# A change to a kernel

A Trainium2 kernel in raw Bass. Each change is traced through the code before it is run; then its result is given, and at the end why.

## The inputs

From the reference program:

~~~python
D_MODEL = 1024
BATCH = 1
SEQ = 256
DEPTH = 2
N_HEADS = 16
HEAD_DIM = D_MODEL // N_HEADS
ROPE_DIM = HEAD_DIM // 4
ROPE_THETA = 500000.0
NSA_KV_HEADS = 4
NSA_GROUP = N_HEADS // NSA_KV_HEADS
CMP_BLOCK = 32
CMP_STRIDE = 16
CMP_HIDDEN = 256
SEL_BLOCK = 64
SEL_TOPK = 16
WINDOW = 512
NSA_Q_CHUNK = 128
NSA_Q_DIM = N_HEADS * HEAD_DIM
NSA_KV_DIM = NSA_KV_HEADS * HEAD_DIM
NSA_IN = NSA_Q_DIM + 6 * NSA_KV_DIM + 3 * N_HEADS
MOBA_BLOCK = 256
MOBA_TOPK = 3
MOBA_Q_CHUNK = 64
D_FF = -(-8 * D_MODEL // (3 * 256)) * 256
ALPHA = (2 * DEPTH) ** 0.25
BETA = (8 * DEPTH) ** -0.25
N_NSA = (DEPTH + 1) // 2
N_MOBA = DEPTH // 2
LN_EPS = 1e-5
LARGE = 1e30
kernel_name = 'hybrid_nsa_moba_deepnorm'
~~~

The reference program's inputs, by name, type and shape:

~~~text
x: float32 [1, 256, 1024]
positions: int32 [1, 256]
nsa_w_in: float32 [1, 1024, 2608]
nsa_w_o: float32 [1, 1024, 1024]
nsa_ck_pos: float32 [1, 32, 64]
nsa_ck_w1: float32 [1, 2048, 256]
nsa_ck_w2: float32 [1, 256, 64]
nsa_cv_pos: float32 [1, 32, 64]
nsa_cv_w1: float32 [1, 2048, 256]
nsa_cv_w2: float32 [1, 256, 64]
moba_w_in: float32 [1, 1024, 3072]
moba_w_o: float32 [1, 1024, 1024]
ffn_wg: float32 [2, 1024, 2816]
ffn_wu: float32 [2, 1024, 2816]
ffn_wd: float32 [2, 2816, 1024]
ln1_g: float32 [2, 1024]
ln1_b: float32 [2, 1024]
ln2_g: float32 [2, 1024]
ln2_b: float32 [2, 1024]
~~~

## The kernel

This version passes the check below. Parts that the changes do not touch are left out, as marked.

~~~python
import math
from contextlib import ExitStack
import numpy as np
import concourse.bass as bass
from concourse import mybir
S = 256
D = 1024
HD = 64
NH = 16
KV = 4
HALF = 2
P = 128
KT = D // P
FF = 2816
FC = 256
NFC = FF // FC
CB = 32
CS = 16
NCMP = (S - CB) // CS + 1
HID = 256
ROPE = HD // 4
THETA = 500000.0
ALPHA = (2 * 2) ** 0.25
EPS = 1e-5
SCALE = HD ** -0.5
NEG = -1e30
UNIT = 2048
RAW = 3
SLOTS = 4
NSA_CHUNKS = 5
MOBA_CHUNKS = 6
U_NSA = 0
U_WO0 = U_NSA + 2 * NSA_CHUNKS
U_FF0 = U_WO0 + 4
U_MOBA = U_FF0 + 3 * NFC
U_WO1 = U_MOBA + 2 * MOBA_CHUNKS
U_FF1 = U_WO1 + 4
UNITS = U_FF1 + 3 * NFC
NSA_JOBS = 16
MOBA_JOBS = 8
JOBS = NSA_JOBS + MOBA_JOBS
def build(nc, x_rows, x_cols, stream, w_gates, w1, w2, cpos, positions, norms, out):
# ... lines 43 to 46 left out
    ALU = mybir.AluOpType
    ACT = mybir.ActivationFunctionType
    AX = mybir.AxisListType
    with ExitStack() as ctx:
        def sb(name, shape, dt=f32):
            return ctx.enter_context(nc.sbuf_tensor(name, shape, dt))
        def sem(name):
            return ctx.enter_context(nc.semaphore(name))
# ... lines 55 to 59 left out
        a_lo = sb("a_lo", [P, HALF, KT, P], f32r)
        kk = sb("kk", [P, 8, S])
        qT = sb("qT", [P, 8, S])
        rows = sb("rows", [P, 2, HALF, 512])
        twice = sb("twice", [P, HALF, 8, 2, HD])
        arena = sb("arena", [P, 8192])
        values = arena[:, 0:2048].rearrange("p (h n) -> p h n", h=HALF)
        probs = arena[:, 3072:4608].rearrange("p (b n) -> p b n", b=2)
        probsT = arena[:, 4608:6144].rearrange("p (b n) -> p b n", b=2)
        silu = arena[:, 6144:6656].rearrange("p (h n) -> p h n", h=HALF)
        h_rows = arena[:, 6656:7168].rearrange("p (h n) -> p h n", h=HALF)
        hid_rep = arena[:, 6656:7168].rearrange("p (m b n) -> p m b n", m=2, b=2)
        e_cmp = arena[:, 7168:7680].rearrange("p (h n c) -> p h n c", h=HALF, c=16)
        e_cmpT = arena[:, 7680:8192].rearrange("p (b h r) -> p b h r", b=2, h=HALF)
        s_cmpT = arena[:, 7680:8192].rearrange("p (b h r) -> p b h r", b=2, h=HALF)
        w1_sb = arena[:, :].rearrange("p (a j n) -> p a j n", a=2, n=HID)
        gain = rows[:, :, :, :].rearrange("p b h n -> p b (h n)")
        h_hi = sb("h_hi", [P, HALF, 2, P], f32r)
        h_lo = sb("h_lo", [P, HALF, 2, P], f32r)
        last_hi = sb("last_hi", [P, HALF, 2, P], f32r)
        last_lo = sb("last_lo", [P, HALF, 2, P], f32r)
        blocks_mem = sb("blocks_mem", [P, 2 * CS * KV * NCMP])
        blocks = blocks_mem[:, :].rearrange("p (t j g n) -> p t j g n", t=2, j=CS, g=KV)
        hid_rows = sb("hid_rows", [P, HID])
        hidT = sb("hidT", [P, 2, 2, KV, 16])
        w2k_sb = sb("w2k_sb", [P, 2, 2, HD])
        w2v_sb = sb("w2v_sb", [P, 2, HD])
        wg_raw = sb("wg_raw", [P, KT, 48])
        wg_hi = sb("wg_hi", [P, KT, 48], f32r)
        wg_lo = sb("wg_lo", [P, KT, 48], f32r)
        cpos_sb = sb("cpos_sb", [P, 2, CS])
        kcz = sb("kcz", [P, KV, 2, 16])
        vcz = blocks_mem[:, 0:1024].rearrange("p (b n d) -> p b n d", b=2, d=HD)
        cmp_stat = sb("cmp_stat", [P, 4, HALF * NH])
        gates = sb("gates", [P, HALF, NH, 3])
        neg_max = sb("neg_max", [P, JOBS, HALF, 2])
        sums = sb("sums", [P, JOBS, HALF, 2])
        coef = sb("coef", [P, JOBS, HALF, 2])
        pos_i = sb("pos_i", [P, HALF], i32)
        pos_f = sb("pos_f", [P, HALF])
        inv = sb("inv", [P, 16])
        phase = sb("phase", [P, 2, 16])
        ang = sb("ang", [P, 3, HALF, 16])
        cos2 = sb("cos2", [P, HALF, 16])
        sin2 = sb("sin2", [P, HALF, 16])
        turn = sb("turn", [P, 2, HALF, 8, 16])
        ident = sb("ident", [P, P])
        ident_b = sb("ident_b", [P, P], bf16)
        causal = sb("causal", [P, 2, P], bf16)
        cmp_mask = sb("cmp_mask", [P, HALF, 16])
        row_ok = sb("row_ok", [P, HALF])
        own_head = sb("own_head", [P, 8])
        bn = sb("bn", [P, 2, 6])
        mean_var = sb("mean_var", [P, 4, HALF, 2])
        var_eps = sb("var_eps", [P, 4, HALF])
        rstd = sb("rstd", [P, 4, HALF])
        minus_half = sb("minus_half", [P, 1])
        warm_in = sb("warm_in", [P, 256], bf16)
        ps = ctx.enter_context(nc.psum_tensor("ps", [P, 8, 512], f32))
        raw_in = [sem(f"raw_in{s}") for s in range(RAW)]
        hi_ready = sem("hi_ready")
        lo_ready = sem("lo_ready")
        w_used = sem("w_used")
        xT_in = [sem(f"xT_in{q}") for q in range(4)]
        piece_in = [sem(f"piece_in{n}") for n in range(3)]
        piece_hi = sem("piece_hi")
        piece_lo = sem("piece_lo")
        warm_in_ready = sem("warm_in_ready")
        warm = sem("warm")
        x_in = sem("x_in")
        small_in = sem("small_in")
        w1_in = sem("w1_in")
        gain_in = sem("gain_in")
        consts = sem("consts")
        a_hi_ready = sem("a_hi_ready")
        a_lo_ready = sem("a_lo_ready")
        wg_hi_ready = sem("wg_hi_ready")
        wg_lo_ready = sem("wg_lo_ready")
        evac = sem("evac")
        roped = sem("roped")
        twice_ready = sem("twice_ready")
        turned = sem("turned")
        set_a = sem("set_a")
        set_v = sem("set_v")
        angles_ready = sem("angles_ready")
        sincos_ready = sem("sincos_ready")
        hid_done = sem("hid_done")
        hid_rows_ready = sem("hid_rows_ready")
        hidT_done = sem("hidT_done")
        hid_ready = sem("hid_ready")
        rep_ready = sem("rep_ready")
        kv_cmp_done = sem("kv_cmp_done")
        kv_cmp_ready = sem("kv_cmp_ready")
        gates_done = sem("gates_done")
        gates_ready = sem("gates_ready")
        gatesT_done = sem("gatesT_done")
        gatesT_ready = sem("gatesT_ready")
        s_cmpT_done = sem("s_cmpT_done")
        s_cmpT_ready = sem("s_cmpT_ready")
        s_cmp_done = sem("s_cmp_done")
        s_cmp_ready = sem("s_cmp_ready")
        e_cmp_ready = sem("e_cmp_ready")
        e_cmp_scaled = sem("e_cmp_scaled")
# ... lines 163 to 189 left out
        SMALL = 6
        A_X, A_O0, A_N0, A_N1, A_O1 = 4, 12, 16, 20, 28
        KC, VC, Q0, Q1, KS, KW, MQ0, MQ1, MK0, MK1 = range(10)
        X_QUARTERS = ((0, 0), (1, 0), (0, 1), (1, 1))
        def nsa_job(i):
            t, branch = i // 2, i % 2
            s = branch * KV + t // 2
            return t, s, (64 * s, 64 * s), branch == 0, branch == 1
        def moba_job(i):
            return i, i, (128 * i, 128 * i + 64), True, True
        NSA = dict(jobs=NSA_JOBS, job=nsa_job, j0=0, a0=A_X, u=U_WO0)
        MOBA = dict(jobs=MOBA_JOBS, job=moba_job, j0=NSA_JOBS, a0=A_N1, u=U_WO1)
        MOBA_BANKS = [0, 2, 0, 2, 6, 6]
        CHUNK_BANKS = ((3, 1), (0, 3))
        AT_ONCE = 4
        TURN_UNITS = 3 * AT_ONCE
        SUM_BANK = [(2, 3, 0, 1), (4, 5, 6, 7)] * 2
        TURN_BANK = [(4, 5, 6, 7), (0, 1, 4, 5)] * 2
        PIECES = (((0, 1), (1, 2), (2, 4)), ((0, 2), (2, 4)))
        WARM_UP = 25
        def open_piece(u, n):
            return 2 * u + n
        def last_piece(u, n):
            return n == len(PIECES[u]) - 1
        acc_flat = ps[:, :, :].rearrange("p b n -> p (b n)")
        x_cols_raw = twice[:, :, :, :, :].rearrange("p h g t d -> p h (g t d)")
        def x_quarter(of, q):
            half, part = X_QUARTERS[q]
            return of[:, half, 512 * part:512 * (part + 1)]
# ... lines 219 to 221 left out
        hT_ps = ps[:, 2, :].rearrange("p (h t r) -> p h t r", h=HALF, t=2)
        def s_bank(b, h):
            return 2 * (1 - b) + h
        def out_ps(t):
            return ps[:, 6 + t % 2, 0:S].rearrange("p (h r) -> p h r", h=HALF)
        win_ps = ps[:, 2:4, :].rearrange("p b (t r) -> p (b t) r", r=S)
        def set_target(k, lo, hi):
            if k in (Q0, Q1, MQ0, MQ1):
                i = k % 2 if k >= MQ0 else k - Q0
                return qT[lo:hi, 4 * i:4 * i + 4, :]
            i = (k - KS) if k < MQ0 else k - MK0
            return kk[lo:hi, 4 * i:4 * i + 4, :]
        @block.sync
        def _(sp):
            def load_x(q):
                sp.dma_start(x_quarter(x_cols_raw, q), x_quarter(x_cols, q)).then_inc(xT_in[q], 16)
            def load_piece(u, n):
                k0, k1 = PIECES[u][n]
                at = slice(512 * k0, 512 * k1)
                landed = raw_in[u] if last_piece(u, n) else piece_in[open_piece(u, n)]
                sp.dma_start(raw[:, u, at], stream[u, :, at]).then_inc(landed, 16)
            load_x(0)
            load_x(1)
            load_piece(0, 2)
            load_x(2)
            load_piece(1, 0)
            load_x(3)
            load_piece(1, 1)
            sp.dma_start(raw[:, 2, :], stream[2]).then_inc(raw_in[2], 16)
            sp.dma_start(pos_i[:, :], positions).then_inc(small_in, 16)
            sp.dma_start(wg_raw[:, :, :], w_gates).then_inc(small_in, 16)
            sp.dma_start(cpos_sb[:, :, :], cpos).then_inc(small_in, 16)
            sp.dma_start(w2k_sb[:, :, 0, :], w2[:, 0, :, :]).then_inc(small_in, 16)
            sp.dma_start(w2k_sb[:, :, 1, :], w2[:, 0, :, :]).then_inc(small_in, 16)
            sp.dma_start(w2v_sb[:, :, :], w2[:, 1, :, :]).then_inc(small_in, 16)
            with sp.Fori(1, UNITS // RAW) as t:
                for s in range(RAW):
                    sp.wait_ge(lo_ready, (t - 1) * RAW + s + 1)
                    unit = stream[bass.ds(t * RAW + s, 1), :, :].rearrange("a p n -> (a p) n")
                    sp.dma_start(raw[:, s, :], unit).then_inc(raw_in[s], 16)
            for part in range(4):
                sp.wait_ge(x_ready, 12 + part + 1)
                half, at = part // 2, slice(512 * (part % 2), 512 * (part % 2 + 1))
                sp.dma_start(out[half, :, at], x[:, half, at]).then_inc(stored, 16)
            sp.wait_ge(stored, 16 * 4)
        @block.gpsimd
        def _(gp):
            steps = [0]
            def link(ins):
                steps[0] += 1
                ins.then_inc(g_step, 1)
                gp.wait_ge(g_step, steps[0])
            nc.gpsimd.memset(minus_half[:, :], -0.5).then_inc(warm, 1)
            freqs = np.power(np.float32(THETA), -np.arange(0, ROPE, 2, dtype=np.float32) / np.float32(ROPE))
            for j in range(ROPE // 2):
                nc.gpsimd.memset(inv[:, j:j + 1], float(freqs[j]))
                nc.gpsimd.memset(inv[:, 8 + j:9 + j], float(freqs[j]))
            nc.gpsimd.memset(phase[:, :, 0:8], 0.0)
            nc.gpsimd.memset(phase[:, 0, 8:16], 0.25)
            nc.gpsimd.memset(phase[:, 1, 8:16], math.pi / 2)
            nc.gpsimd.memset(row_ok[:, :], 1.0)
            nc.gpsimd.memset(own_head[:, :], 1.0)
            nc.gpsimd.memset(causal[:, :, :], 0.0)
            nc.gpsimd.memset(cmp_mask[:, :, :], 0.0)
            nc.gpsimd.memset(hidT[:, :, :, :, :], 0.0)
            nc.gpsimd.memset(kcz[:, :, :, :], 0.0)
            nc.gpsimd.memset(hid_rows[:, :], 0.0)
            nc.gpsimd.memset(ident_b[:, :], 0.0)
            link(nc.gpsimd.memset(ident[:, :], 0.0))
            for m in (ident, ident_b):
                nc.gpsimd.affine_select(out=m[:, :], in_=m[:, :], compare_op=ALU.not_equal, fill=1.0, base=0,
                                        pattern=[[-1, P]], channel_multiplier=1)
            nc.gpsimd.affine_select(out=causal[:, :, :], in_=causal[:, :, :], compare_op=ALU.is_ge, fill=NEG,
                                    base=0, pattern=[[0, 2], [-1, P]], channel_multiplier=1)
            nc.gpsimd.affine_select(out=cmp_mask[:, :, :], in_=cmp_mask[:, :, :], compare_op=ALU.is_ge, fill=NEG,
                                    base=1 - CB, pattern=[[P, HALF], [-CS, 16]], channel_multiplier=1)
            nc.gpsimd.affine_select(out=row_ok[:, :], in_=row_ok[:, :], compare_op=ALU.is_ge, fill=0.0,
                                    base=1 - CB, pattern=[[P, HALF]], channel_multiplier=1)
            link(nc.gpsimd.affine_select(out=own_head[:, :], in_=own_head[:, :], compare_op=ALU.is_ge, fill=0.0,
                                         base=0, pattern=[[-16, 8]], channel_multiplier=1))
            nc.gpsimd.affine_select(out=own_head[:, :], in_=own_head[:, :], compare_op=ALU.is_ge, fill=0.0,
                                    base=15, pattern=[[16, 8]], channel_multiplier=-1).then_inc(consts, 1)
            def load_gain(l):
                gp.dma_start(gain[:, 0, :], norms[l, 0:1, :].to_broadcast([P, D])).then_inc(gain_in, 16)
                gp.dma_start(gain[:, 1, :], norms[l, 1:2, :].to_broadcast([P, D])).then_inc(gain_in, 16)
            def roots(l):
                for half in range(HALF):
                    gp.wait_ge(var_ready, 2 * l + half + 1)
                    nc.gpsimd.tensor_tensor(rstd[:, l, half:half + 1], var_eps[:, l, half:half + 1],
                                            minus_half[:, :], ALU.pow).then_inc(rstd_ready, 1)
            def rows_done(sets, doubled):
                gp.wait_ge(turned, sets)
                gp.wait_ge(twice_ready, doubled)
            rows_done(Q1 + 1, 2)
            load_gain(0)
            roots(0)
            gp.wait_ge(x_ready, 4)
            load_gain(1)
            roots(1)
            rows_done(MK1 + 1, 2)
            load_gain(2)
            roots(2)
            gp.wait_ge(x_ready, 12)
            load_gain(3)
            roots(3)
        @block.scalar
        def _(act):
            units = [0]
            def copy(dst, src, scale=1.0):
                return nc.scalar.activation(dst, src, ACT.Copy, scale=scale)
            def round_unit(u, later=0):
                act.wait_ge(raw_in[u % RAW], 16 * TURN_UNITS // RAW * later + 16 * (u // RAW + 1))
                if u >= SLOTS:
                    act.wait_ge(w_used, TURN_UNITS * later + (u - SLOTS + 1))
                copy(w_hi[:, u % SLOTS, :], raw[:, u % RAW, :]).then_inc(hi_ready, 1)
            def round_to(end):
                for u in range(units[0], end):
                    round_unit(u)
                units[0] = max(units[0], end)
            def write_twice(b, lo, hi):
                for t in range(2):
                    last = copy(twice[:, :, lo:hi, t, :],
                                rows[:, b, :, HD * lo:HD * hi].rearrange("p h (g d) -> p h g d", d=HD))
                return last
            def copy_set(k):
                act.wait_ge(turned, k + 1)
                copy(set_target(k, 0, HD), (win_ps if k == KW else set_ps)[0:HD]).then_inc(set_a, 1)
            for n in range(2):
                at = slice(512 * n, 512 * (n + 1))
                act.dma_start(raw[:, 0, at], stream[0, :, at]).then_inc(piece_in[n], 16)
            act.wait_ge(warm, 1)
            copy(cmp_stat[:, 3, 0:1], minus_half[:, :])
            def x_hi(q):
                act.wait_ge(xT_in[q], 16)
                copy(x_quarter(a_hi_flat, q), x_quarter(x_cols_raw, q)).then_inc(a_hi_ready, 1)
            def part_hi(u, n):
                k0, k1 = PIECES[u][n]
                at = slice(512 * k0, 512 * k1)
                if last_piece(u, n):
                    act.wait_ge(raw_in[u], 16)
                else:
                    act.wait_ge(piece_in[open_piece(u, n)], 16)
                copy(w_hi[:, u, at], raw[:, u, at]).then_inc(hi_ready if last_piece(u, n) else piece_hi, 1)
# ... lines 365 to 377 left out
            def load_w1(piece):
                at = slice(CS // 2 * (piece % 2), CS // 2 * (piece % 2 + 1))
                act.dma_start(w1_sb[:, piece // 2, at], w1[:, piece // 2, at]).then_inc(w1_in, 16)
            load_w1(0)
# ... lines 382 to 411 left out
            for kv in range(2):
                at = slice(HD * kv, HD * kv + KV * NCMP)
                last = nc.scalar.activation(hid_rows[at, :], ps[at, 6, 0:HID], ACT.Gelu_apprx_tanh)
            last.then_inc(hid_rows_ready, 1)
# ... lines 416 to 433 left out
            def attend(jobs, job, j0, a0, u, evacuate_values):
                def exp(i):
# ... lines 436 to 439 left out
                    for half in range(HALF):
                        keys = P * (half + 1)
                        for h in range(2):
                            at = 2 * P * half + h * keys
                            last = nc.scalar.activation(probs[:, b, at:at + keys],
                                                        ps[:, s_bank(b, h), P * half:P * half + keys], ACT.Exp,
                                                        bias=neg_max[:, j0 + i, half, h:h + 1],
                                                        accum_out=sums[:, j0 + i, half, h:h + 1])
                    last.then_inc(p_ready, 1)
                def outputs_hi(i):
                    act.wait_ge(pv_done, j0 + i + 1)
                    t = job(i)[0]
                    copy(a_hi[:, :, t, :], out_ps(t)).then_inc(a_hi_ready, 1)
# ... lines 453 to 470 left out
            def norm_hi(l, u):
                round_to(u + 2 if l % 2 == 0 else u + 3)
                for half in range(HALF):
                    for part in range(2):
                        act.wait_ge(xT_done, 4 * l + 2 * half + part + 1)
                        copy(a_hi[:, half, 4 * part:4 * part + 4, :],
                             ps[:, TURN_BANK[l][2 * half + part], :].rearrange("p (k r) -> p k r", k=4)
                             ).then_inc(a_hi_ready, 1)
                    if half == 0:
                        round_to(u + 4)
            def ffn(u0, c0):
                def silu_of(c, whole):
                    act.wait_ge(w_used, whole)
                    nc.scalar.activation(silu[:, :, :], ps[:, 0:2, 0:FC], ACT.Silu).then_inc(silu_ready, 1)
                def silu_half(half, bank):
                    return nc.scalar.activation(silu[:, half, :], ps[:, bank, 0:FC], ACT.Silu)
                def hidden_hi(c, hi=h_hi):
                    act.wait_ge(hT_done, c0 + c + 1)
                    copy(hi[:, :, :, :], hT_ps).then_inc(h_hi_ready, 1)
# ... lines 490 to 516 left out
            def nsa_values():
                act.wait_ge(w_used, U_WO0)
                copy(values[:, :, 0:512], ps[:, 6:8, :]).then_inc(evac, 1)
            def moba_values(n):
                act.wait_ge(w_used, U_MOBA + 2 * (4 + n) + 2)
                copy(values[:, :, 512 * n:512 * (n + 1)], ps[:, 6:8, :]).then_inc(evac, 1)
# ... lines 523 to 545 left out
        def _(dve):
            steps = [0]
            units = [0]
            def link(ins):
                steps[0] += 1
                ins.then_inc(v_step, 1)
                dve.wait_ge(v_step, steps[0])
            def step(ins):
                steps[0] += 1
                ins.then_inc(v_step, 1)
                return steps[0]
            def minus(dst, a, b):
                return nc.vector.tensor_tensor(dst, a, b, ALU.subtract)
            def rest_of_unit(u, later=0):
                dve.wait_ge(hi_ready, TURN_UNITS * later + (u + 1))
                minus(w_lo[:, u % SLOTS, :], raw[:, u % RAW, :], w_hi[:, u % SLOTS, :].bitcast(f32)).then_inc(lo_ready, 1)
            def rest_to(end):
                for u in range(units[0], end):
                    rest_of_unit(u)
                units[0] = max(units[0], end)
            def rotate(b, chunks, count, heads):
                dve.wait_ge(evac, chunks)
                r = rows[:, b, :, 0:heads * HD].rearrange("p h (n d) -> p h n d", d=HD)
                t, u = turn[:, 0, :, 0:heads, :], turn[:, 1, :, 0:heads, :]
                def wide(table, lo, hi):
                    return table[:, :, lo:hi].unsqueeze(2).to_broadcast([P, HALF, heads, hi - lo])
                nc.vector.tensor_tensor(t, r[:, :, :, 0:16], wide(cos2, 0, 16), ALU.mult)
                nc.vector.tensor_tensor(u[:, :, :, 0:8], r[:, :, :, 8:16], wide(sin2, 0, 8), ALU.mult)
                link(nc.vector.tensor_tensor(u[:, :, :, 8:16], r[:, :, :, 0:8], wide(sin2, 8, 16), ALU.mult))
                nc.vector.tensor_tensor(r[:, :, :, 0:16], t, u, ALU.add).then_inc(roped, 1)
                dve.wait_ge(roped, count)
            def copy_set(k):
                dve.wait_ge(turned, k + 1)
                nc.vector.tensor_copy(set_target(k, HD, P), (win_ps if k == KW else set_ps)[HD:P]).then_inc(set_v, 1)
            def x_lo(q):
                dve.wait_ge(a_hi_ready, q + 1)
                minus(x_quarter(a_lo_flat, q), x_quarter(x_cols_raw, q),
                      x_quarter(a_hi_flat, q).bitcast(f32)).then_inc(a_lo_ready, 1)
            def part_lo(u, n):
                k0, k1 = PIECES[u][n]
                at = slice(512 * k0, 512 * k1)
                if last_piece(u, n):
                    dve.wait_ge(hi_ready, u + 1)
                else:
                    dve.wait_ge(piece_hi, open_piece(u, n) + 1)
                minus(w_lo[:, u, at], raw[:, u, at],
                      w_hi[:, u, at].bitcast(f32)).then_inc(lo_ready if last_piece(u, n) else piece_lo, 1)
            nc.vector.memset(warm_in[:, :], 1.0).then_inc(warm_in_ready, 1)
            x_lo(0)
            part_lo(0, 0)
# ... lines 596 to 605 left out
            dve.wait_ge(consts, 1)
            link(nc.vector.tensor_copy(pos_f[:, :], pos_i[:, :]))
            link(nc.vector.tensor_tensor(ang[:, 0], pos_f[:, :].unsqueeze(2).to_broadcast([P, HALF, 16]),
                                         inv[:, :].unsqueeze(1).to_broadcast([P, HALF, 16]), ALU.mult))
            link(nc.vector.scalar_tensor_tensor(ang[:, 1], ang[:, 0], 1.0 / (2 * math.pi),
                                                phase[:, 0:1, :].to_broadcast([P, HALF, 16]), ALU.mult, ALU.add))
            ROUND = 1.5 * 2.0 ** 23
            link(nc.vector.tensor_scalar(ang[:, 1], ang[:, 1], ROUND, None, ALU.add))
            link(nc.vector.tensor_scalar(ang[:, 1], ang[:, 1], ROUND, None, ALU.subtract))
            C1 = 6.28125
            C2 = float(np.floor((2 * math.pi - C1) * 2 ** 20) / 2 ** 20)
            C3 = 2 * math.pi - C1 - C2
            for part in (C1, C2, C3):
                link(nc.vector.scalar_tensor_tensor(ang[:, 0], ang[:, 1], -part, ang[:, 0], ALU.mult, ALU.add))
            link(nc.vector.tensor_tensor(ang[:, 0], ang[:, 0], phase[:, 1:2, :].to_broadcast([P, HALF, 16]), ALU.add))
            LIMIT = 3.1415925
            nc.vector.tensor_scalar(ang[:, 1], ang[:, 0], LIMIT, -LIMIT, ALU.min, ALU.max).then_inc(angles_ready, 1)
# ... lines 623 to 628 left out
            nc.vector.tensor_scalar(sin2[:, :, 0:8], ang[:, 2, :, 0:8], -1.0, None, ALU.mult)
            link(nc.vector.tensor_copy(sin2[:, :, 8:16], ang[:, 2, :, 0:8]))
            rotate(0, 1, 1, KV)
            rest_to(5)
            for kv, k in ((0, KC), (1, VC)):
                dve.wait_ge(turned, k + 1)
                for part in range(2):
                    lo = HD * part
                    src = ps[lo:lo + HD, 4 + 2 * kv:6 + 2 * kv, :].rearrange("p b (g n j) -> p j (b g) n", n=16, j=CS)
                    last = nc.vector.tensor_tensor(
                        blocks[lo:lo + HD, kv, :, :, :], src[:, :, :, part:part + NCMP],
# ... lines 640 to 668 left out
            dve.wait_ge(s_cmp_done, 1)
            link(nc.vector.tensor_tensor(
                e_cmp[:, :, :, :], ps[:, 1, :].rearrange("p (h n c) -> p h n c", h=HALF, c=16),
                cmp_mask[:, :, :].unsqueeze(2).to_broadcast([P, HALF, NH, 16]), ALU.add))
            rotate(1, 4, 4, 8)
            link(nc.vector.tensor_reduce(cmp_stat[:, 0, :].rearrange("p (h n) -> p h n", h=HALF), e_cmp, AX.X, ALU.max))
            minus(e_cmp, e_cmp, cmp_stat[:, 0, :].rearrange("p (h n) -> p h n", h=HALF).unsqueeze(3)
                  .to_broadcast([P, HALF, NH, 16])).then_inc(s_cmp_ready, 1)
            dve.wait_ge(e_cmp_ready, 1)
            link(nc.vector.tensor_reduce(cmp_stat[:, 1, :].rearrange("p (h n) -> p h n", h=HALF), e_cmp, AX.X, ALU.add))
            link(nc.vector.reciprocal(cmp_stat[:, 2, :], cmp_stat[:, 1, :]))
            dve.wait_ge(gates_ready, 1)
            by_head = cmp_stat[:, 2:4, :].rearrange("p s (h n) -> p s h n", h=HALF)
            link(nc.vector.tensor_tensor(by_head[:, 1], by_head[:, 0], gates[:, :, :, 0], ALU.mult))
            link(nc.vector.tensor_tensor(by_head[:, 0], by_head[:, 1],
                                         row_ok[:, :].unsqueeze(2).to_broadcast([P, HALF, NH]), ALU.mult))
            nc.vector.tensor_tensor(e_cmp[:, :, :, :], e_cmp[:, :, :, :], by_head[:, 0].unsqueeze(3).to_broadcast([P, HALF, NH, 16]),
# ... lines 686 to 688 left out
            def attend(jobs, job, j0, a0, u):
                def row_maxima(i):
                    b = i % 2
                    dve.wait_ge(s_ready, j0 + i + 1)
                    for half in range(HALF):
                        keys = P * (half + 1)
                        last = nc.vector.tensor_reduce(
                            neg_max[:, j0 + i, half, :],
                            ps[:, s_bank(b, 0):s_bank(b, 1) + 1, P * half:P * half + keys], AX.X, ALU.max, negate=True)
                    last.then_inc(max_ready, 1)
                def scale_probs(i):
                    dve.wait_ge(p_ready, j0 + i + 1)
                    link(nc.vector.reciprocal(coef[:, j0 + i, :, :], sums[:, j0 + i, :, :]))
                    for half in range(HALF):
                        keys = P * (half + 1)
                        for h in range(2):
                            at = slice(2 * P * half + h * keys, 2 * P * half + (h + 1) * keys)
                            one_over_sum = coef[:, j0 + i, half, h:h + 1]
                            if j0 == 0:
# ... lines 708 to 714 left out
                def outputs_lo(i):
                    t = job(i)[0]
                    dve.wait_ge(a_hi_ready, a0 + t + 1)
                    minus(a_lo[:, :, t, :], out_ps(t), a_hi[:, :, t, :].bitcast(f32)).then_inc(a_lo_ready, 1)
# ... lines 719 to 738 left out
            def norm(l, u, a0):
                def quarter_sums(half, part):
                    if half == 1 and (part == 1 or l % 2 == 0):
                        dve.wait_ge(w_used, u - 1 + part)
                    else:
                        dve.wait_ge(sums_done, 5 * (l // 2) + 2 * (l % 2) + 2 * half + part + 1)
                def add_residual(half, part):
                    at = slice(512 * part, 512 * (part + 1))
                    quarter_sums(half, part)
                    return step(nc.vector.scalar_tensor_tensor(x[:, half, at], x[:, half, at], ALPHA,
                                                               ps[:, SUM_BANK[l][2 * half + part], :], ALU.mult, ALU.add))
                def quarter_statistics(half, part):
                    dve.wait_ge(v_step, add_residual(half, part))
                    return step(nc.vector.bn_stats(bn[:, part, :], x[:, half, 512 * part:512 * (part + 1)]))
                def last_quarter_statistics(half):
                    dve.wait_ge(v_step, quarter_statistics(half, 1))
                    aggregated = step(nc.vector.bn_aggr(mean_var[:, l, half, :], bn[:, :, :].rearrange("p a b -> p (a b)")))
                    dve.wait_ge(v_step, aggregated)
                    nc.vector.tensor_scalar(var_eps[:, l, half:half + 1], mean_var[:, l, half, 1:2],
                                            EPS, None, ALU.add).then_inc(var_ready, 1)
                def finish(half):
                    for part in range(2):
                        at = slice(512 * part, 512 * (part + 1))
                        last = step(nc.vector.scalar_tensor_tensor(x[:, half, at], x[:, half, at], mean_var[:, l, half, 0:1],
                                                                   gain[:, 0, at], ALU.subtract, ALU.mult))
                    dve.wait_ge(rstd_ready, 2 * l + half + 1)
                    dve.wait_ge(v_step, last)
                    for part in range(2):
                        at = slice(512 * part, 512 * (part + 1))
                        nc.vector.scalar_tensor_tensor(x[:, half, at], x[:, half, at], rstd[:, l, half:half + 1],
                                                       gain[:, 1, at], ALU.mult, ALU.add).then_inc(x_ready, 1)
                def columns_lo(half, part):
                    dve.wait_ge(a_hi_ready, a0 + 2 * half + part + 1)
                    minus(a_lo[:, half, 4 * part:4 * part + 4, :],
                          ps[:, TURN_BANK[l][2 * half + part], :].rearrange("p (k r) -> p k r", k=4),
                          a_hi[:, half, 4 * part:4 * part + 4, :].bitcast(f32)).then_inc(a_lo_ready, 1)
# ... lines 775 to 794 left out
                def hidden(c):
                    dve.wait_ge(silu_ready, c0 + c + 1)
                    nc.vector.tensor_tensor(h_rows[:, :, :], silu[:, :, :], ps[:, 0:2, FC:2 * FC],
                                            ALU.mult).then_inc(h_ready, 1)
                def hidden_lo(c, hi=h_hi, lo=h_lo):
                    dve.wait_ge(h_hi_ready, c0 + c + 1)
                    minus(lo[:, :, :, :], hT_ps, hi[:, :, :, :].bitcast(f32)).then_inc(h_lo_ready, 1)
                def hidden_half(half, bank):
                    return nc.vector.tensor_tensor(h_rows[:, half, :], silu[:, half, :], ps[:, bank, FC:2 * FC], ALU.mult)
# ... lines 804 to 847 left out
            norm(3, UNITS, None)
        @block.tensor
        def _(pe):
            def product(dst, hi, lo, m_hi, m_lo, start, stop):
                nc.tensor.matmul(dst, hi, m_hi, start=start, stop=False)
                nc.tensor.matmul(dst, hi, m_lo, start=False, stop=False)
                return nc.tensor.matmul(dst, lo, m_hi, start=False, stop=stop)
            def rows_by_weights(u, unit, half, bank, tiles=range(4)):
                s = u % SLOTS
                for k in tiles:
                    at = slice(512 * k, 512 * (k + 1))
                    kt = 4 * unit + k
                    last = product(ps[:, bank, :], a_hi[:, half, kt, :], a_lo[:, half, kt, :],
                                   w_hi[:, s, at], w_lo[:, s, at], start=kt == 0, stop=kt == KT - 1)
                return last
            def one_unit(u, unit, banks, halves=(0, 1), count=None):
                pe.wait_ge(lo_ready, (u if count is None else count) + unit + 1)
                for half in halves:
                    last = rows_by_weights(u + unit, unit, half, banks[half])
                if 1 in halves:
                    last.then_inc(w_used, 1)
            def chunk(u, banks, count=None):
                for unit in range(2):
                    one_unit(u, unit, banks, count=count)
            def turn_x(l, half):
                for part in range(2):
                    pe.wait_ge(x_ready, 4 * l + 2 * half + part + 1)
                    for k in range(4 * part, 4 * part + 4):
                        at = 512 * TURN_BANK[l][2 * half] + P * k
                        last = nc.tensor.transpose(acc_flat[:, at:at + P], x[:, half, P * k:P * (k + 1)], ident[:, :])
                    last.then_inc(xT_done, 1)
            def first_chunk(u, ready, l, banks, next_bank):
# ... lines 880 to 894 left out
            def set_free(k):
                if k > Q0:
                    pe.wait_ge(set_a, k - 2)
                pe.wait_ge(set_v, k)
            def turn_rows(k, b):
                for t in range(4):
                    for half in range(HALF):
                        last = nc.tensor.transpose(set_ps[:, t, P * half:P * (half + 1)],
                                                   rows[:, b, half, P * t:P * (t + 1)], ident[:, :])
                last.then_inc(turned, 1)
            def turn_twice(g0, dst):
                for g in range(KV):
                    for half in range(HALF):
                        last = nc.tensor.transpose(dst[:, g, P * half:P * (half + 1)],
                                                   twice[:, half, g0 + g, :, :].rearrange("p t d -> p (t d)"), ident[:, :])
                last.then_inc(turned, 1)
            pe.wait_ge(warm_in_ready, 1)
            for _ in range(WARM_UP):
                nc.tensor.matmul(ps[:, 7, 0:256], warm_in[:, 0:P], warm_in[:, :], start=True, stop=True)
            for u in range(2):
                for n, (k0, k1) in enumerate(PIECES[u]):
# ... lines 916 to 941 left out
            for half in range(HALF):
                last = nc.tensor.transpose(ps[:, 7, 48 * half:48 * (half + 1)], hid_rows[0:48, P * half:P * (half + 1)],
                                           ident[0:48, 0:48])
            last.then_inc(gates_done, 1)
            one_unit(4, 1, (0, 1))
            pe.wait_ge(w1_in, 16 * 4)
            for j in range(CS):
                for kv in range(2):
                    last = nc.tensor.matmul(ps[HD * kv:HD * kv + KV * NCMP, 6, 0:HID],
                                            blocks[:, kv, j, :, :].rearrange("p g n -> p (g n)"), w1_sb[:, kv, j, :],
                                            start=j == 0, stop=j == CS - 1)
# ... lines 953 to 959 left out
            for m in range(2):
                last = nc.tensor.transpose(ps[:, 6, HID + P * m:HID + P * (m + 1)],
                                           hid_rows[:, P * m:P * (m + 1)], ident[:, :])
            last.then_inc(hidT_done, 1)
            one_unit(6, 0, (2, 3), halves=(1,))
            pe.wait_ge(rep_ready, 1)
            pe.wait_ge(evac, 3)
            for m in range(2):
                nc.tensor.matmul(ps[:, 1, 0:64], w2k_sb[:, m, :, :].rearrange("p t d -> p (t d)"),
                                 hidT[:, m, 0, :, :].rearrange("p g n -> p (g n)"), start=m == 0, stop=m == 1)
            for hb in range(2):
                for m in range(2):
                    last = nc.tensor.matmul(ps[:, 1, 64 * (hb + 1):64 * (hb + 2)], hid_rep[:, m, hb, :], w2v_sb[:, m, :],
                                            start=m == 0, stop=m == 1)
            last.then_inc(kv_cmp_done, 1)
            one_unit(6, 1, (2, 3), halves=(0,))
            pe.wait_ge(set_a, 2)
            pe.wait_ge(set_v, Q1 + 1)
            pe.wait_ge(kv_cmp_ready, 1)
            for t in range(8):
                on, at = 32 * (t % 4), S * (t // 4)
                last = nc.tensor.matmul(ps[on:on + 32, 0, at:at + S], kcz[:, t // 2, :, :].rearrange("p t n -> p (t n)"),
                                        qT[:, t, :], start=True, stop=True)
            last.then_inc(s_cmpT_done, 1)
            one_unit(6, 1, (2, 3), halves=(1,))
            pe.wait_ge(s_cmpT_ready, 1)
            for half in range(HALF):
                for b in range(2):
                    at = 256 * half + P * b
                    last = nc.tensor.transpose(ps[:, 1, at:at + P], s_cmpT[:, b, half, :], ident[:, :])
            last.then_inc(s_cmp_done, 1)
            pe.wait_ge(gates_ready, 1)
            one_unit(8, 0, (6, 7))
            pe.wait_ge(twice_ready, 2)
            turn_twice(0, set_ps)
            pe.wait_ge(evac, 4)
            turn_twice(4, win_ps)
            def scores(job, j0, i):
                q, k = job(i)[:2]
                b = i % 2
                if j0 + i >= 2:
                    pe.wait_ge(p_ready, j0 + i - 1)
                for half in range(HALF):
                    keys = P * (half + 1)
                    for h in range(2):
                        on = slice(HD * h, HD * (h + 1))
                        nc.tensor.matmul(ps[:, s_bank(b, h), P * half:P * half + keys], qT[on, q, P * half:P * (half + 1)],
                                         kk[on, k, 0:keys], start=half == 0, stop=False)
                for h in range(2):
                    diagonal = ps[:, s_bank(b, h), :].rearrange("p (c k) -> p c k", k=S)[:, :, 0:P]
                    last = nc.tensor.matmul(diagonal, ident_b[:, :], causal[:, :, :], start=False, stop=True)
                last.then_inc(s_ready, 1)
            def turn_probs(i_all):
                b = i_all % 2
                pe.wait_ge(p_scaled, i_all + 1)
                if i_all > 0:
                    pe.wait_ge(pT_ready_a, i_all)
                    pe.wait_ge(pT_ready_v, i_all)
                for h in range(2):
                    for half in range(HALF):
                        at = 256 * half + h * P * (half + 1)
                        nc.tensor.transpose(acc_flat[:, 2048 + P * (2 * h + half):2048 + P * (2 * h + half + 1)],
                                            probs[:, b, at:at + P], ident[:, :])
                for h in range(2):
                    at = 256 + h * S + P
                    last = nc.tensor.transpose(acc_flat[:, 2560 + P * h:2560 + P * (h + 1)], probs[:, b, at:at + P], ident[:, :])
                last.then_inc(pT_done, 1)
            def weigh_values(job, j0, i, a0):
                t, _, cols, first, last_one = job(i)
                b = i % 2
                pe.wait_ge(pT_ready_a, j0 + i + 1)
                pe.wait_ge(pT_ready_v, j0 + i + 1)
                if t >= 2 and first:
                    pe.wait_ge(a_lo_ready, a0 + t - 1)
                dst = ps[:, 6 + t % 2, 0:S]
                if j0 == 0 and first:
                    nc.tensor.matmul(dst, vcz[:, t // 4, 2 * (t % 4):2 * (t % 4) + 2, :].rearrange("p n d -> p (n d)"),
                                     e_cmpT[:, t // 4, :, :].rearrange("p h r -> p (h r)"), start=True, stop=False)
                for h in range(2):
                    nc.tensor.matmul(dst[HD * h:HD * (h + 1)], values[:, 0, cols[h]:cols[h] + HD],
                                     probsT[:, b, S * h:S * (h + 1)], start=j0 > 0, stop=False)
                for h in range(2):
                    last = nc.tensor.matmul(dst[HD * h:HD * (h + 1), P:S], values[:, 1, cols[h]:cols[h] + HD],
                                            probsT[:, b, 512 + P * h:512 + P * (h + 1)], start=False, stop=last_one)
                last.then_inc(pv_done, 1)
            def attend(jobs, job, j0, a0, u):
                for i in range(jobs):
                    if i + 2 < jobs:
                        scores(job, j0, i + 2)
                    else:
                        c = i - (jobs - 2)
                        if c == 0:
                            pe.wait_ge(a_lo_ready, a0 + 4)
                            pe.wait_ge(p_ready, j0 + jobs - 1)
                        pe.wait_ge(lo_ready, u + c + 1)
                        rows_by_weights(u + c, 0, 0, SUM_BANK[0][c])
# ... lines 1056 to 1063 left out
            def output_weights(u, a0, l):
                for unit in range(2, 4):
                    pe.wait_ge(lo_ready, u + unit + 1)
                    pe.wait_ge(a_lo_ready, a0 + 7)
                    rows_by_weights(u + unit, 1, 0, SUM_BANK[l][unit - 2], tiles=range(3))
                    pe.wait_ge(a_lo_ready, a0 + 8)
                    rows_by_weights(u + unit, 1, 0, SUM_BANK[l][unit - 2], tiles=range(3, 4)).then_inc(sums_done, 1)
                for unit in range(4):
                    if unit == 2:
                        turn_x(l, 0)
                    rows_by_weights(u + unit, unit // 2, 1, SUM_BANK[l][2 + unit % 2]).then_inc(w_used, 1)
            def ffn(u0, c0, ready, l):
                def down_part(s, half, k, hi, lo, start, stop, c):
                    at = slice(1024 * k + 512 * c, 1024 * k + 512 * (c + 1))
                    return product(ps[:, 4 + 2 * half + c, :], hi[:, half, k, :], lo[:, half, k, :],
                                   w_hi[:, s, at], w_lo[:, s, at], start=start, stop=stop)
                def down(s, start):
                    for half in range(HALF):
                        for k in range(2):
                            for c in range(2):
                                last = down_part(s, half, k, h_hi, h_lo, start and k == 0, False, c)
                    last.then_inc(w_used, 1)
                def turn_hidden(c):
                    pe.wait_ge(h_ready, c0 + c + 1)
                    for half in range(HALF):
                        for t in range(2):
                            last = nc.tensor.transpose(hT_ps[:, half, t, :], h_rows[:, half, P * t:P * (t + 1)], ident[:, :])
                    last.then_inc(hT_done, 1)
                def step(c, at, later):
                    chunk(at - 1, (0, 1), count=later + (at - 1))
                    pe.wait_ge(h_lo_ready, c0 + c)
                    pe.wait_ge(lo_ready, later + (at + 2))
                    down((at + 1) % SLOTS, False)
                    turn_hidden(c)
                first_chunk(u0, ready, l, CHUNK_BANKS[0], CHUNK_BANKS[1][0])
# ... lines 1099 to 1106 left out
                pe.wait_ge(lo_ready, u0 + 5)
                down((u0 + 4) % SLOTS, True)
                turn_hidden(1)
                with pe.Fori(0, (NFC - 3) // AT_ONCE) as t:
# ... lines 1111 to 1117 left out
                for cols in range(2):
                    down_part(s_before, 0, 0, h_hi, h_lo, False, False, cols)
                turn_hidden(c)
                for cols in range(2):
                    down_part(s_before, 0, 1, h_hi, h_lo, False, False, cols)
                pe.wait_ge(h_lo_ready, c0 + NFC)
                pe.wait_ge(lo_ready, u0 + 3 * NFC)
                for cols in range(2):
                    for k in range(2):
                        last = down_part(s_last, 0, k, last_hi, last_lo, False, k == 1, cols)
                    last.then_inc(sums_done, 1)
                for k in range(2):
                    for cols in range(2):
                        last = down_part(s_before, 1, k, h_hi, h_lo, False, False, cols)
                last.then_inc(w_used, 1)
                for cols in range(2):
                    if cols == 1 and l + 1 < 3:
                        turn_x(l + 1, 0)
                    for k in range(2):
                        last = down_part(s_last, 1, k, last_hi, last_lo, False, k == 1, cols)
                    last.then_inc(sums_done if cols == 0 else w_used, 1)
            one_unit(8, 1, (6, 7), halves=(0,))
            pe.wait_ge(e_cmp_scaled, 1)
            for hb in range(2):
                for half in range(HALF):
                    at = P * (2 * hb + half)
                    last = nc.tensor.transpose(ps[:, 1, at:at + P],
                                               e_cmp[:, half, 8 * hb:8 * hb + 8, :].rearrange("p n c -> p (n c)"), ident[:, :])
            last.then_inc(e_cmpT_done, 1)
            pe.wait_ge(set_a, KW - 1)
# ... lines 1148 to 1177 left out
def _unit(block):
    return block.reshape(-1, P, block.shape[-1]).transpose(1, 0, 2).reshape(P, -1)
def _columns(w, lo, hi):
    return [_unit(w[512 * i:512 * (i + 1), lo:hi]) for i in range(2)]
def _output(w):
    cols = [_columns(w, 512 * c, 512 * (c + 1)) for c in range(2)]
    return [cols[c][tiles] for tiles in range(2) for c in range(2)]
def _network(wg, wu, wd):
    units = []
    for c in range(NFC):
        at = slice(FC * c, FC * (c + 1))
        units += _columns(np.concatenate([wg[:, at], wu[:, at]], axis=1), 0, 2 * FC)
        if c > 0:
            units.append(_unit(wd[FC * (c - 1):FC * c]))
    units.append(_unit(wd[FC * (NFC - 1):]))
    return units
def kernel(x, positions, nsa_w_in, nsa_w_o, nsa_ck_pos, nsa_ck_w1, nsa_ck_w2, nsa_cv_pos, nsa_cv_w1, nsa_cv_w2,
# ... lines 1195 to 1198 left out
    w_in, w_moba = a["nsa_w_in"][0], a["moba_w_in"][0]
    kv = NH * HD
    part = [w_in[:, kv + 256 * i:kv + 256 * (i + 1)] for i in range(6)]
    chunks = [np.concatenate([part[0], part[1]], axis=1), w_in[:, 0:512], w_in[:, 512:1024],
# ... lines 1203 to 1210 left out
    def halves(w):
        return w.reshape(2, CS, HD, -1).transpose(0, 2, 1, 3).reshape(P, CS, -1)
    rows = a["x"][0].reshape(HALF, P, D)
    arrays = {
        "x_rows": rows.transpose(1, 0, 2),
        "x_cols": rows.reshape(HALF, P, KT, P).transpose(3, 0, 2, 1).reshape(P, HALF, KT * P),
        "stream": np.stack(units),
        "w_gates": w_in[:, kv + 6 * KV * HD:].reshape(KT, P, 3 * NH).transpose(1, 0, 2),
        "w1": np.stack([halves(a["nsa_ck_w1"][0]), halves(a["nsa_cv_w1"][0])], axis=1),
        "w2": np.stack([a[n][0].reshape(2, P, HD).transpose(1, 0, 2) for n in ("nsa_ck_w2", "nsa_cv_w2")], axis=1),
        "cpos": np.stack([a[n][0].reshape(2, CS, HD).transpose(0, 2, 1).reshape(P, CS)
                          for n in ("nsa_ck_pos", "nsa_cv_pos")], axis=1),
        "positions": a["positions"][0].reshape(HALF, P).transpose(1, 0),
        "norms": np.stack([np.stack([a[f"ln{i}_{p}"][l] for p in "gb"]) for l in range(2) for i in (1, 2)]),
    }
    nc = bacc.Bacc("TRN2", target_bir_lowering=False, num_devices=1)
    ins = {}
    for name, value in arrays.items():
        arrays[name] = np.ascontiguousarray(value)
        ins[name] = nc.dram_tensor(name, arrays[name].shape, mybir.dt.from_np(arrays[name].dtype),
                                   kind="ExternalInput").ap()
    out = nc.dram_tensor("out", [HALF, P, D], mybir.dt.float32, kind="ExternalOutput").ap()
# ... lines 1233 to 1237 left out
~~~

## The check

Each version is built for the chip and then run in the instruction-level simulator with its race detector on. The run must end, and the outputs must be finite and agree with the reference within bounds. A version can fail by a data race, a semaphore race, a deadlock, NaN or inf, wrong values, a read of memory that it has not written, or a refusal by the build. The simulator fills memory that was never written with NaN and refuses most reads of bytes that still belong to an earlier tile.

## Change 1, to the kernel above

~~~diff
--- before.py
+++ after.py
@@ -104,8 +104,8 @@
         sin2 = sb("sin2", [P, HALF, 16])
         turn = sb("turn", [P, 2, HALF, 8, 16])
         ident = sb("ident", [P, P])
-        ident_b = sb("ident_b", [P, P], bf16)
-        causal = sb("causal", [P, 2, P], bf16)
+        ident_b = sb("ident_b", [P, 2, P], bf16)
+        causal = sb("causal", [P, 2, 2, P], bf16)
         cmp_mask = sb("cmp_mask", [P, HALF, 16])
         row_ok = sb("row_ok", [P, HALF])
         own_head = sb("own_head", [P, 8])
@@ -281,18 +281,23 @@
             nc.gpsimd.memset(phase[:, 1, 8:16], math.pi / 2)
             nc.gpsimd.memset(row_ok[:, :], 1.0)
             nc.gpsimd.memset(own_head[:, :], 1.0)
-            nc.gpsimd.memset(causal[:, :, :], 0.0)
+            nc.gpsimd.memset(causal[:, :, :, :], 0.0)
             nc.gpsimd.memset(cmp_mask[:, :, :], 0.0)
             nc.gpsimd.memset(hidT[:, :, :, :, :], 0.0)
             nc.gpsimd.memset(kcz[:, :, :, :], 0.0)
             nc.gpsimd.memset(hid_rows[:, :], 0.0)
-            nc.gpsimd.memset(ident_b[:, :], 0.0)
+            nc.gpsimd.memset(ident_b[:, :, :], 0.0)
             link(nc.gpsimd.memset(ident[:, :], 0.0))
-            for m in (ident, ident_b):
-                nc.gpsimd.affine_select(out=m[:, :], in_=m[:, :], compare_op=ALU.not_equal, fill=1.0, base=0,
-                                        pattern=[[-1, P]], channel_multiplier=1)
-            nc.gpsimd.affine_select(out=causal[:, :, :], in_=causal[:, :, :], compare_op=ALU.is_ge, fill=NEG,
-                                    base=0, pattern=[[0, 2], [-1, P]], channel_multiplier=1)
+            nc.gpsimd.affine_select(out=ident[:, :], in_=ident[:, :], compare_op=ALU.not_equal, fill=1.0, base=0,
+                                    pattern=[[-1, P]], channel_multiplier=1)
+            for h in range(2):
+                on = slice(HD * h, HD * (h + 1))
+                nc.gpsimd.affine_select(out=ident_b[on, :, :], in_=ident_b[on, :, :], compare_op=ALU.not_equal, fill=1.0,
+                                        base=0, pattern=[[HD, 2], [-1, P]], channel_multiplier=1)
+            for h in range(2):
+                on = slice(HD * h, HD * (h + 1))
+                nc.gpsimd.affine_select(out=causal[on, :, :, :], in_=causal[on, :, :, :], compare_op=ALU.is_ge, fill=NEG,
+                                        base=0, pattern=[[HD, 2], [0, 2], [-1, P]], channel_multiplier=1)
             nc.gpsimd.affine_select(out=cmp_mask[:, :, :], in_=cmp_mask[:, :, :], compare_op=ALU.is_ge, fill=NEG,
                                     base=1 - CB, pattern=[[P, HALF], [-CS, 16]], channel_multiplier=1)
             nc.gpsimd.affine_select(out=row_ok[:, :], in_=row_ok[:, :], compare_op=ALU.is_ge, fill=0.0,
@@ -1005,9 +1010,11 @@
                         on = slice(HD * h, HD * (h + 1))
                         nc.tensor.matmul(ps[:, s_bank(b, h), P * half:P * half + keys], qT[on, q, P * half:P * (half + 1)],
                                          kk[on, k, 0:keys], start=half == 0, stop=False)
-                for h in range(2):
-                    diagonal = ps[:, s_bank(b, h), :].rearrange("p (c k) -> p c k", k=S)[:, :, 0:P]
-                    last = nc.tensor.matmul(diagonal, ident_b[:, :], causal[:, :, :], start=False, stop=True)
+                for n in range(2):
+                    for h in range(2):
+                        on = slice(HD * h, HD * (h + 1))
+                        diagonal = ps[:, s_bank(b, h), :].rearrange("p (c k) -> p c k", k=S)[:, :, 0:P]
+                        last = nc.tensor.matmul(diagonal, ident_b[on, n, :], causal[on, n, :, :], start=False, stop=n == 1)
                 last.then_inc(s_ready, 1)
             def turn_probs(i_all):
                 b = i_all % 2
~~~

### Trace

1. The diff, hunk by hunk.
 - Tiles: `ident_b` goes from [P, P] to [P, 2, P] bf16; `causal` goes from [P, 2, P] to [P, 2, 2, P] bf16.
 - GpSimd memsets: both take the new ranks.
 - GpSimd selects: the loop over `(ident, ident_b)` becomes one select for `ident`, two for `ident_b` on partitions 0-63 and 64-127, and two for `causal` on the same halves.
 - PE `scores`: two K=128 mask matmuls become four K=64 ones, over n and h, into `s_bank(b, h)`. `last.then_inc(s_ready, 1)` stays.

2. Space. Growth is 256 + 512 = 768 B per partition. The declarations at lines 55-59 are left out; used names and shapes imply `x` 8192, `raw` 24576, `w_hi` 32768, `w_lo` 32768, `a_hi` 8192, or 106496 B.
 - `a_lo`, `kk`, `qT`, `rows`, `twice` are 8192 each: 147456. `arena` 32768: 180224. Four `h_*`/`last_*` tiles 8192: 188416. `blocks_mem` 7680: 196096.
 - `hid_rows` 1024, `hidT` 1024, `w2k_sb` 1024, `w2v_sb` 512: 199680. Three `wg_*` 4608: 204288. `cpos_sb` 128, `kcz` 512, `cmp_stat` 512, `gates` 384: 205824.
 - `neg_max`, `sums`, `coef` 1152: 206976. `pos_i`, `pos_f` 16, `inv` 64, `phase` 128, `ang` 384, `cos2` and `sin2` 256, `turn` 2048: 209872. `ident` 512: 210384.
 - New `ident_b` 512 and `causal` 1024: 211920. `cmp_mask` 128, `row_ok` 8, `own_head` 32, `bn` 48, `mean_var` 64, `var_eps` 32, `rstd` 32, `minus_half` 4, `warm_in` 512 make 860: 212780.

3. Is 212780 within the limit? The Trainium skill's SBUF page gives 224 KiB less 16 KiB scratch, about 208 KiB, or 212992 B. That leaves 212 B. Rounding small tiles to 32 B adds 24 each for `pos_i`, `pos_f` and `row_ok`, 16 for `bn` and 28 for `minus_half`: 116 B, total 212896, still 96 B below. The sum fits on the inferred declarations. A coarser alignment or a small builder reserve could break it, and neither is printed. This remains a residual risk.

4. What do the `ident_b` selects write? The condition value is 64n + p - k, with p counted inside the operand, and equality is filled with 1. For n=0, p=0 the one is at k=0; n=0, p=63 gives k=63; n=1, p=0 gives k=64; n=1, p=63 gives k=127. Both partition halves hold the same pair of blocks.
 If p were the absolute partition, half h=1 would have n=0 at k=64..127 and no one at all for n=1, and head 1's mask would be wrong. The old selects all start at partition 0 and do not settle it. The Trainium skill does not say how the select counts. Its description of an operand as a start address with a channel count fits counting from the operand's start, but does not prove it.

5. What does `causal` hold under the same count? Keep 0 where 64n + p - k >= 0, otherwise `NEG`. The pattern `[[HD, 2], [0, 2], [-1, P]]` matches free shape [2, 2, 128]. Row (n, p) is mask row 64n + p, repeated for the two query halves. For n=1, p=0, keys 0..64 stay 0 and 65..127 are `NEG`. This is the old row 64.

6. Is the product unchanged? For n, out[m, :] = sum over p of `ident_b[on, n, m]` times `causal[on, n]`. n=0 gives rows 0..63 their mask and adds zero to rows 64..127; n=1 does the reverse. Terms 0 * -1e30 are zero, because `NEG` is finite in bf16. The sum over both n equals the old K=128 product for each h.

7. Shapes and legality. Stationary is [64, 128] and moving is [64, 2, 128], 256 columns, both bf16 and both starting at partition 64h. Output is 128 partitions by 2 x 128 fp32, in one bank. The GpSimd operands are SBUF and have at most three free dims. A row start of 0 or 64 is a legal row tile, the same as the QK product's `on`.

8. Accumulation bits. In bank `s_bank(b, h)`, half 0 has `start=True` on columns 0:128 and clears the bank. Half 1 writes 128:384 with `start=False` onto cleared bits and so overwrites. `diagonal` covers 0:128 and 256:384, all written, so n=0 adds and n=1 adds. M is 128 in each, so every quadrant is covered. `stop=n == 1` closes each bank's group once.

9. Can row tiles collide in a bank? The PSUM page of the Trainium skill warns that two row tiles must not write one bank at once. Row tile 0-63 writes `s_bank(b, 0)`, both in QK and in the mask; 64-127 writes `s_bank(b, 1)`. For b=0 these are banks 2 and 3; for b=1, banks 0 and 1. No bank sees two row tiles within `scores`. Neighbouring `turn_probs` goes to banks 4 and 5 with full rows, and full-row matmuls share rows with either tile.

10. Does one increment cover four matmuls? The last is n=1, h=1; the n=1, h=0 matmul is on another row tile and may overlap it. The Trainium skill's TensorE page says matmuls complete in program order across tiles and that one increment on the last tile's matmul is sound. So `dve.wait_ge(s_ready, j0 + i + 1)` covers both banks. Job 0 raises it to 1, NSA job 15 to 16, the last MoBA job to 24, the same counts as before.

11. Reuse of the banks: scores i=2 waits `p_ready` >= 1, so exp of job 0 has left banks 2 and 3; job 23 waits for 22. The new matmuls sit behind that wait.

12. Who writes the constants? The memsets of `ident_b` and `causal` precede `link(nc.gpsimd.memset(ident...))` on GpSimd. Each core works through its own 16 partitions in order, so every select follows its own partitions' memset. The two halves are disjoint. The `own_head` link and `consts` come after all the selects. `steps` still counts two links here. PE's own wait on `consts` is in omitted lines, but `scores` follows `gates_ready`, `s_cmp` and `e_cmp` traffic; DVE printed `dve.wait_ge(consts, 1)` before building the cos/sin tables that `rotate` uses, and `qT` comes from rotated rows. The constants are therefore complete before any score.

13. Weighing. No race, changed count or missing write was found. The riskiest new access is `ident_b[on, n, :]` at partition 64, closed by the select on `ident_b[on, :, :]` with pattern `[[HD, 2], [-1, P]]` if the channel counts from the operand's start. The bank question is closed by `s_bank(b, h)` being paired with `on`. The remaining risks are a refusal for space, with 96 to 212 B to spare, and then wrong values from absolute channel counting. The forecast is a pass.

Verdict before the run: it passes the check (chance of passing: 73 in 100).

### Result

The version was refused by the build.

~~~text
AssertionError: ran out of SBUF while allocating tensor warm_in (dt.bfloat16[128, 256]); need 512B, have 476B (base=228868, top=229344)
  line 1240, in kernel: build(nc, ins["x_rows"], ins["x_cols"], ins["stream"], ins["w_gates"],
  line 117, in build: warm_in = sb("warm_in", [P, 256], bf16)
  line 52, in sb: return ctx.enter_context(nc.sbuf_tensor(name, shape, dt))
~~~

## Trying a fix

The message says that `warm_in` needs 512 B per partition and has 476: top 229344 minus base 228868. The allocator is 36 B short. Step 3 found 212 B left from inferred sizes and took that for a fit; the allocator's own base and top overrule it, the difference likely lying in left-out declarations or a reserve. Change 1 added 256 B to `ident_b` and 512 B to `causal`, so the old version had less than 768 B to spare after `warm_in`. A repair must save at least 36 B while keeping the four K=64 products. The two blocks of `ident_b` are shifts of one diagonal, so a 192-column tile, read as two overlapping windows, serves both and saves 128 B. All its readers are printed, whereas shrinking `warm_in` might meet one in left-out lines.

~~~diff
--- before.py
+++ after.py
@@ -105,5 +105,5 @@
         turn = sb("turn", [P, 2, HALF, 8, 16])
         ident = sb("ident", [P, P])
-        ident_b = sb("ident_b", [P, 2, P], bf16)
+        ident_b = sb("ident_b", [P, HD + P], bf16)
         causal = sb("causal", [P, 2, 2, P], bf16)
         cmp_mask = sb("cmp_mask", [P, HALF, 16])
@@ -287,5 +287,5 @@
             nc.gpsimd.memset(kcz[:, :, :, :], 0.0)
             nc.gpsimd.memset(hid_rows[:, :], 0.0)
-            nc.gpsimd.memset(ident_b[:, :, :], 0.0)
+            nc.gpsimd.memset(ident_b[:, :], 0.0)
             link(nc.gpsimd.memset(ident[:, :], 0.0))
             nc.gpsimd.affine_select(out=ident[:, :], in_=ident[:, :], compare_op=ALU.not_equal, fill=1.0, base=0,
@@ -293,6 +293,6 @@
             for h in range(2):
                 on = slice(HD * h, HD * (h + 1))
-                nc.gpsimd.affine_select(out=ident_b[on, :, :], in_=ident_b[on, :, :], compare_op=ALU.not_equal, fill=1.0,
-                                        base=0, pattern=[[HD, 2], [-1, P]], channel_multiplier=1)
+                nc.gpsimd.affine_select(out=ident_b[on, :], in_=ident_b[on, :], compare_op=ALU.not_equal, fill=1.0,
+                                        base=HD, pattern=[[-1, HD + P]], channel_multiplier=1)
             for h in range(2):
                 on = slice(HD * h, HD * (h + 1))
@@ -1015,5 +1015,6 @@
                         on = slice(HD * h, HD * (h + 1))
                         diagonal = ps[:, s_bank(b, h), :].rearrange("p (c k) -> p c k", k=S)[:, :, 0:P]
-                        last = nc.tensor.matmul(diagonal, ident_b[on, n, :], causal[on, n, :, :], start=False, stop=n == 1)
+                        window = slice(HD * (1 - n), HD * (1 - n) + P)
+                        last = nc.tensor.matmul(diagonal, ident_b[on, window], causal[on, n, :, :], start=False, stop=n == 1)
                 last.then_inc(s_ready, 1)
             def turn_probs(i_all):
~~~

`ident_b` takes 384 B instead of 512, so 604 B stand before `warm_in`, which needs 512. The one sits at column p + 64: window 64:192 gives k = p for n=0, window 0:128 gives k = p + 64 for n=1. The `ident` link still orders the memset before the selects. The new risk is an offset slip in the windows; the hidden one is channel counting from the operand's start and the K=64 accumulation, neither yet run. A pass is likely. Chance of passing: 86 in 100.

The patched version failed with a data race.

~~~text
RaceCondition: Serialization hazard (Pool instruction with Q7 core 4 reading SBUF partitions 64-79 then Pool instruction with Q7 core 0 reading SBUF partitions 64-79): the earlier instruction is Pool instruction #35 and engine Pool is only synchronized with Pool instructions through #33 when the current instruction issues; two Q7 cores both reading, or both writing, the same 16 SBUF partitions at the same time can corrupt data and hang the Pool engine (seen on trn2 hardware). Make the Pool engine wait for the earlier instruction's completion before it issues the current one.
Earlier instruction:
I-148 :  PL TensorScalarAffineSelect out=[dt.float32@ident_set:[[128, 128], [1, 128]]] in=[R[Pool_val_1065353216_149], dt.float32@ident_set:[[128, 128], [1, 128]]] base=0 pattern=[[-1, 128]] channel_multiplier=1 compare_op=AluOpType.not_equal fill_value=nan 
Current instruction:
[cut]
~~~

### A second try, on top of the first

The first fault is gone: the build now finds room, and the run shows a second fault that the space refusal hid. The earlier instruction, Pool #35, is the select on all 128 partitions of `ident`, where core 4 serves 64-79. The current instruction is cut; likely it is the `ident_b` select on 64-127. Cores are counted from its start partition, so core 0 serves 64-79 there. Pool has waited only through #33, and different tiles do not help. Change 1 set this off by splitting the selects. The reverse switch comes after the `causal` select on 64-127, when `cmp_mask` goes back to all partitions. A repair must wait at both switches. Between them every select uses cores 0-3 for its half, each partition keeping its core, so `ident` and `causal` are the places.

~~~diff
--- before.py
+++ after.py
@@ -289,6 +289,6 @@
             nc.gpsimd.memset(ident_b[:, :], 0.0)
             link(nc.gpsimd.memset(ident[:, :], 0.0))
-            nc.gpsimd.affine_select(out=ident[:, :], in_=ident[:, :], compare_op=ALU.not_equal, fill=1.0, base=0,
-                                    pattern=[[-1, P]], channel_multiplier=1)
+            link(nc.gpsimd.affine_select(out=ident[:, :], in_=ident[:, :], compare_op=ALU.not_equal, fill=1.0, base=0,
+                                         pattern=[[-1, P]], channel_multiplier=1))
             for h in range(2):
                 on = slice(HD * h, HD * (h + 1))
@@ -297,6 +297,6 @@
             for h in range(2):
                 on = slice(HD * h, HD * (h + 1))
-                nc.gpsimd.affine_select(out=causal[on, :, :, :], in_=causal[on, :, :, :], compare_op=ALU.is_ge, fill=NEG,
-                                        base=0, pattern=[[HD, 2], [0, 2], [-1, P]], channel_multiplier=1)
+                link(nc.gpsimd.affine_select(out=causal[on, :, :, :], in_=causal[on, :, :, :], compare_op=ALU.is_ge, fill=NEG,
+                                             base=0, pattern=[[HD, 2], [0, 2], [-1, P]], channel_multiplier=1))
             nc.gpsimd.affine_select(out=cmp_mask[:, :, :], in_=cmp_mask[:, :, :], compare_op=ALU.is_ge, fill=NEG,
                                     base=1 - CB, pattern=[[P, HALF], [-CS, 16]], channel_multiplier=1)
~~~

The wait after `ident` retires the full-width work before core 0 takes 64-79, and the wait after the second `causal` select retires the half-width work before `cmp_mask`. `link` counts its own steps, so three more raise `g_step` to 5 with matching waits, provided that no left-out line uses it. No space is added. The window arithmetic, the channel count and the K=64 accumulation have still not been confirmed by values, which is the main remaining risk; a pass is likely. Chance of passing: 88 in 100.

The patched version passed the check.

The run confirms the space, the two core switches and, by values, the window arithmetic and K=64 masks; the patched version was not run on a chip. It cures both faults, keeping the four K=64 products. The wait after the first-half `causal` select is more order than needed. No hunk was tested alone. "All its readers are printed" and the doubt over `warm_in` guessed at left-out lines.

## Why change 1 failed

Resident SBUF tensors must fit together below the allocator's top, which is its own figure and not a sum of shapes. Before the change they fitted.

The second rule comes from the race message: Q7 cores are counted from the operand's start partition, so Pool must wait for the earlier instruction's completion before another core reads 16 partitions that it read, or writes 16 that it wrote, whatever the tiles. Before the change all these memsets and selects started at partition 0, and each partition kept its core.

On a chip. The build refuses this version, so no program exists and nothing reaches a chip.

The trace in hindsight. Step 3 failed: "The sum fits on the inferred declarations", after a rounded total "still 96 B below". The tile sum recounts to 212780, 212268 of it before `warm_in`. The allocator's base less 16384 B of scratch is 212484, which is 216 B more. Likely 88 B is 32 B alignment (`pos_i`, `pos_f`, `row_ok`, `bn`) and 128 B is held by the builder. The top also lies 32 B lower than assumed. Step 3 named "a small builder reserve", yet step 13 still forecast a pass.

Step 12's "Each core works through its own 16 partitions in order" is false for the half-width selects. `link(nc.gpsimd.memset(ident[:, :], 0.0))` orders the memsets before them, but nothing ordered the full-width `ident` select before the `ident_b` select at partition 64, or the last `causal` select before `cmp_mask`. Step 13's "No race" therefore fails too. Steps 4 and 13 left the channel count open. The patched version keeps the `causal` pattern and counts `ident_b` the same way, and its values agree.

To carry over. When a change enlarges resident SBUF tiles and the byte sum lands within about 250 bytes of 208 KiB, treat the build as likely to refuse: here 32 B below the top and about 216 B beyond the bare tile sum decided it. When a change splits a Pool instruction by partitions or moves its start partition, recount the cores from each operand's start and look for a completion wait wherever a partition changes core.
